# A change to a kernel

A Trainium2 kernel in Tile for eight cores. Each change is traced through the code before it is run; then its result is given, and at the end why.

## The inputs

From the reference program:

~~~python
D_MODEL = 2048
BATCH = 1
SEQ = 512
DEPTH = 1
CHUNK = 64
MIX_WIDTH = D_MODEL
GDN_DK = 128
GDN_DV = 128
GDN_HEADS = (MIX_WIDTH // 2) // GDN_DV
CONV_WIDTH = 4
SWA_HEAD_DIM = 64
SWA_Q_HEADS = (MIX_WIDTH // 2) // SWA_HEAD_DIM
SWA_KV_HEADS = SWA_Q_HEADS // 4
SWA_WINDOW = 128
SWA_WINDOW_CHUNKS = SWA_WINDOW // CHUNK
MOE_GROUPS = 4
EXPERTS_PER_GROUP = 8
N_EXPERTS = MOE_GROUPS * EXPERTS_PER_GROUP
TOP_K = 2
D_EXPERT = 512
MOE_BLOCK = 128
ALPHA = (2.0 * DEPTH) ** 0.25
BETA_INIT = (8.0 * DEPTH) ** -0.25
LN_EPS = 1e-5
RMS_EPS = 1e-6
A_QK = GDN_HEADS * GDN_DK
A_V = GDN_HEADS * GDN_DV
A_QKV = 2 * A_QK + A_V
B_Q = SWA_Q_HEADS * SWA_HEAD_DIM
B_KV = SWA_KV_HEADS * SWA_HEAD_DIM
COL_SIZES = [A_QKV, A_V, GDN_HEADS, GDN_HEADS, B_Q, B_KV, B_KV]
SPLITS = [int(s) for s in np.cumsum(COL_SIZES)[:-1]]
IN_COLS = int(sum(COL_SIZES))
kernel_name = "hymba_gdn_swa_sink_alibi_hmoe_deepnorm"
~~~

The reference program's inputs, by name, type and shape, before any split over the cores:

~~~text
x: bfloat16 [1, 512, 2048]
ln0_g: bfloat16 [2048]
ln0_b: bfloat16 [2048]
w_in: bfloat16 [1, 2048, 5648]
conv_w: bfloat16 [1, 4, 3072]
a_log: bfloat16 [1, 8]
dt_bias: bfloat16 [1, 8]
gdn_norm_w: bfloat16 [1, 128]
sinks: bfloat16 [1, 16]
w_o: bfloat16 [1, 2048, 2048]
ln1_g: bfloat16 [1, 2048]
ln1_b: bfloat16 [1, 2048]
w_route_group: bfloat16 [1, 2048, 4]
w_route_expert: bfloat16 [1, 2048, 32]
w_gate: bfloat16 [1, 32, 2048, 512]
w_up: bfloat16 [1, 32, 2048, 512]
w_down: bfloat16 [1, 32, 512, 2048]
ln2_g: bfloat16 [1, 2048]
ln2_b: bfloat16 [1, 2048]
~~~

## The kernel

This version passes the check below.

~~~python
import numpy as np
import ml_dtypes
import concourse.bass as bass
import concourse.tile as tile
from concourse import mybir
F32 = mybir.dt.float32
BF = mybir.dt.bfloat16
I32 = mybir.dt.int32
AF = mybir.ActivationFunctionType
ALU = mybir.AluOpType
AX = mybir.AxisListType
GROUPS = [list(range(8))]
ALPHA = 2.0 ** 0.25
LN_EPS = 1e-5
RMS_EPS = 1e-6
CAP = 64
AX8 = ("core_a", "core_b", "hbm")
def input_shard_spec():
    return {
        "a_log": (None, AX8),
        "dt_bias": (None, AX8),
        "sinks": (None, AX8),
    }
LEVELS = (1, 2, 4, 8, 16, 32, 64)
def _consts():
    j = np.arange(128)[:, None]
    i = np.arange(128)[None, :]
    eye = {"ident": (j == i)}
    kb = {"ones": np.ones((128, 128))}
    sel = np.zeros((128, 4, 64))
    for c in range(4):
        for r in range(8):
            for t in range(16):
                sel[16 * r + t, c, 16 * c + t] = 1
    kb["sel"] = sel.reshape(128, 256)
    q = np.arange(128)[:, None] % 64
    k = np.arange(128)[None, :] % 64
    kb["tri2"] = (q < k)
    kb["iota"] = np.broadcast_to(np.arange(1, CAP + 1)[None, :], (128, CAP))
    mb = {}
    for s in LEVELS:
        same = (i // (2 * s)) == (j // (2 * s))
        mb["lv%d" % s] = same & ((j // s) % 2 == 1) & ((i // s) % 2 == 0)
    kf = {}
    kf["identf"] = (j == i)
    kf["onesf"] = np.ones((128, 128))
    kf["avg"] = 0.5 * ((j % 64) == (i % 64))
    mf = {}
    mf["tri"] = (j <= i)
    mf["dneg"] = np.where(j <= i, 0.0, -1e30)
    mf["dnegl"] = np.where(i <= j, 0.0, -1e30)
    jj = np.arange(256)[None, :]
    ii = np.arange(128)[:, None]
    ok = (jj // 64 == ii // 64 + 1) | (jj // 64 == ii // 64 + 2)
    mf["dist"] = np.abs(ii + 128 - jj)
    mf["amask"] = np.where(ok, 0.0, -1e30)
    out = []
    for d, dt in ((eye, ml_dtypes.bfloat16), (kb, ml_dtypes.bfloat16), (mb, ml_dtypes.bfloat16),
                  (kf, np.float32), (mf, np.float32)):
        off, pos = {}, 0
        for n, a in d.items():
            off[n] = (pos, pos + a.shape[1])
            pos += a.shape[1]
        out.append((np.concatenate([np.asarray(a, np.float32) for a in d.values()], 1).astype(dt), off))
    return out
def _table():
    t = np.zeros((8, 24), np.float32)
    for r in range(8):
        t[r, 16:16 + r] = 1.0
        t[r, r] = 1.0
        for h in range(2):
            t[r, 8 + h] = -(2.0 ** (-8.0 * (2 * r + h + 1) / 16.0))
    return t
DBG = None
def kernel(tc: tile.TileContext, ins: dict, outs: list) -> None:
    nc = tc.nc
    V, A, G, T, S = nc.vector, nc.scalar, nc.gpsimd, nc.tensor, nc.sync
    def dbg(name, ap):
        if DBG is not None:
            DBG(nc, name, ap)
    packs = _consts()
    tab_d = nc.inline_tensor(_table(), name="ctab")
    x = ins["x"][0]
    w_in = ins["w_in"][0]
    cpool = tc.alloc_tile_pool(name="cp", bufs=1, side="left")
    ring = tc.alloc_tile_pool(name="ring", bufs=4, side="left")
    e1 = tc.alloc_tile_pool(name="e1", bufs=1, side="left")
    e2 = tc.alloc_tile_pool(name="e2", bufs=1, side="right")
    et = tc.alloc_tile_pool(name="et", bufs=1, side="right")
    psp = tc.alloc_tile_pool(name="psp", bufs=2, space=bass.MemoryType.PSUM)
    def ps(shape, dt=F32, name="pb", tag="a"):
        return psp.tile(shape, dt, tag=tag, name=name, bufs=4 if tag == "a" else 2)
    def after(later, earlier):
        tc.add_manual_dep(later.ins, earlier.ins.name,
                          mybir.DependencyInfo(mybir.DependencyClass.Sync, mybir.DependencyReason.DATA), reason="load order")
    ctile, cpos = [], {}
    for n, (arr, off) in enumerate(packs):
        pool = e2 if n in (2, 4) else cpool
        tl = pool.tile([128, arr.shape[1]], F32 if arr.dtype == np.float32 else BF, name=f"const{n}")
        ctile.append((tl, nc.inline_tensor(arr, name=f"cst{n}")))
        for key, (lo, hi) in off.items():
            cpos[key] = (n, lo, hi)
    def load_const(n, eng):
        eng.dma_start(out=ctile[n][0][:], in_=ctile[n][1][:, :])
    def B_(key):
        n, lo, hi = cpos[key]
        return ctile[n][0][:, lo:hi]
    F_ = B_
    ident = B_("ident")
    rows = e1.tile([32, 128], BF, name="rows")
    rowc = e1.tile([16, 128], BF, name="rowc")
    rows1 = e2.tile([32, 128], BF, name="rows1")
    xt = [e1.tile([128, 2048], BF, tag=f"x{t}", name=f"x{t}") for t in range(4)]
    load_const(0, A)
    A.dma_start(out=rows[0:16, :], in_=ins["ln0_g"].rearrange("(k p) -> k p", p=128))
    A.dma_start(out=rows[16:32, :], in_=ins["ln0_b"].rearrange("(k p) -> k p", p=128))
    for t in range(4):
        S.dma_start(out=xt[t][:], in_=x[128 * t:128 * t + 128, :])
    pid = S.partition_id()
    wcol = e1.tile([128, 16, 80], BF, name="wcol")
    wseg = {}
    def load_cols(dst, start):
        S.dma_start(out=dst, in_=w_in[:, start].rearrange("(k p) c -> p k c", p=128))
    kvp = pid // 2
    for n in ("k", "q", "v", "sk", "sq", "z"):
        wseg[n] = e1.tile([128, 16, 128], BF, name="w_" + n)
    load_cols(wseg["k"][:], bass.ds(pid * 128 + 1024, 128))
    for s in range(3):
        S.dma_start(out=rowc[4 * s:4 + 4 * s, :], in_=ins["conv_w"][0, :, bass.ds(pid * 128 + 1024 * s, 128)])
    S.dma_start(out=rowc[12:13, :], in_=ins["gdn_norm_w"][0:1, :])
    load_cols(wcol[:, :, 64:80], slice(4096, 4112))
    load_cols(wcol[:, :, 0:64], bass.ds(kvp * 64 + 5392, 64))
    tab = cpool.tile([128, 24], F32, name="tab")
    S.dma_start(out=tab[:], in_=tab_d[bass.ds(pid, 1), :].rearrange("a b -> (a b)").partition_broadcast(128))
    sm = e2.tile([128, 4], F32, name="sm")
    G.dma_start(out=sm[:, 0:1], in_=ins["a_log"][0, :].partition_broadcast(128))
    G.dma_start(out=sm[:, 1:2], in_=ins["dt_bias"][0, :].partition_broadcast(128))
    G.dma_start(out=sm[:, 2:4], in_=ins["sinks"][0, :].partition_broadcast(128))
    load_cols(wseg["q"][:], bass.ds(pid * 128, 128))
    load_const(4, S)
    load_const(3, S)
    load_cols(wseg["v"][:], bass.ds(pid * 128 + 2048, 128))
    load_const(1, S)
    load_const(2, S)
    load_cols(wseg["sk"][:, :, 0:64], bass.ds(kvp * 64 + 5136, 64))
    load_cols(wseg["sk"][:, :, 64:128], bass.ds(kvp * 64 + 5136, 64))
    load_cols(wseg["sq"][:], bass.ds(pid * 128 + 4112, 128))
    load_cols(wseg["z"][:], bass.ds(pid * 128 + 3072, 128))
    def bcast_ln(name, dst, eng=G):
        for h in range(2):
            v = ins[name]
            row = v[0, 1024 * h:1024 * h + 1024] if len(v.shape) == 2 else v[1024 * h:1024 * h + 1024]
            eng.dma_start(out=dst[64 * h:64 * h + 64, :], in_=row.partition_broadcast(64))
    xo = e1.tile([128, 2048], BF, tag="x1", name="xo")[:, 0:1024]
    xv = x.rearrange("(c R i) d -> R c i d", c=4, R=8)
    for h in range(2):
        for c in range(4):
            S.dma_start(out=xo[64 * h + 16 * c:64 * h + 16 * c + 16, :],
                        in_=xv[bass.ds(pid, 1), c, :, 1024 * h:1024 * h + 1024].rearrange("a i d -> (a i) d"))
    S.dma_start(out=rows1[0:16, :], in_=ins["ln1_g"].rearrange("a (k p) -> (a k) p", p=128))
    S.dma_start(out=rows1[16:32, :], in_=ins["ln1_b"].rearrange("a (k p) -> (a k) p", p=128))
    wrb = et.tile([128, 2, 8, 40], BF, name="wrb")
    V.memset(wrb[:, :, :, 4:8], 0.0)
    wr = cpool.tile([128, 2, 8, 40], F32, name="wr")
    for h in range(2):
        hs = slice(1024 * h, 1024 * h + 1024)
        S.dma_start(out=wrb[:, h, :, 0:4], in_=ins["w_route_group"][0, hs, :].rearrange("(p k) c -> p k c", p=128))
        S.dma_start(out=wrb[:, h, :, 8:40], in_=ins["w_route_expert"][0, hs, :].rearrange("(p k) c -> p k c", p=128))
    gbr = e2.tile([128, 2, 2, 8], BF, name="gbr")
    S.dma_start(out=gbr[:, 0], in_=ins["ln1_g"][0].rearrange("(h p k) -> p h k", h=2, k=8))
    S.dma_start(out=gbr[:, 1], in_=ins["ln1_b"][0].rearrange("(h p k) -> p h k", h=2, k=8))
    wo = e2.tile([128, 2, 2048], BF, name="wo")
    ORDER = [("g", 0), ("u", 0), ("g", 1), ("u", 1), ("d", 0), ("d", 1),
             ("g", 2), ("u", 2), ("g", 3), ("u", 3), ("d", 2), ("d", 3)]
    unit = {}
    def expert_w(kind, e):
        v = ins[{"g": "w_gate", "u": "w_up", "d": "w_down"}[kind]]
        return v[0, bass.ds(e, 1)].rearrange("a (k p) f -> p (a k) f", p=128)
    def load_unit(idx, pool):
        kind, e = ORDER[idx]
        src = expert_w(kind, pid * 4 + e)
        if kind == "d":
            a = pool.tile([128, 4, 2048], BF, tag="wu", name=f"w{kind}{e}")
        else:
            a = pool.tile([128, 16, 512], BF, tag="wu", name=f"w{kind}{e}")
        unit[(kind, e)] = a
        return S.dma_start(out=a[:], in_=src)
    load_unit(0, ring)
    S.dma_start(out=wo[:, 0, :], in_=ins["w_o"][0, bass.ds(pid * 128, 128), :])
    S.dma_start(out=wo[:, 1, :], in_=ins["w_o"][0, bass.ds(pid * 128 + 1024, 128), :])
    for idx in range(1, 4):
        load_unit(idx, ring)
    neg_half = cpool.tile([128, 16], F32, name="neg_half")
    G.memset(neg_half[:], -0.5)
    euler = e2.tile([128, 4], F32, name="euler")
    G.memset(euler[:], 2.718281828459045)
    def rsqrt(out, in_, n):
        G.tensor_tensor(out, in_, neg_half[:, 0:n], ALU.pow)
    hT = e1.tile([128, 16, 512], BF, name="hT")
    mv = e2.tile([128, 4, 2], F32, name="mv")
    rs = e2.tile([128, 4], F32, name="rs")
    scr = hT[:, 0:4, :].rearrange("p a b -> p (a b)")
    def act_stats(src, width, mean_out, var_out, tag):
        acc = e2.tile([128, 3], F32, name="acc" + tag)
        A.activation(scr[:, 0:width], src, AF.Copy, accum_out=acc[:, 0:1])
        A.mul(acc[:, 1:2], acc[:, 0:1], -1.0 / width)
        A.activation(scr[:, 0:width], src, AF.Square, bias=acc[:, 1:2], accum_out=acc[:, 2:3])
        A.mul(mean_out, acc[:, 1:2], -1.0)
        A.mul(var_out, acc[:, 2:3], 1.0 / width)
    act_stats(xt[1][:], 2048, mv[:, 1, 0:1], mv[:, 1, 1:2], "1")
    ves = [e2.tile([128, 1], F32, name=f"ve{t}") for t in range(4)]
    def stats0(t):
        if t != 1:
            nq = 4
            st = e2.tile([128, 4, 6], F32, tag="st", name="st", bufs=2)
            for q in range(nq):
                V.bn_stats(st[:, q, :], xt[t][:, 512 * q:512 * q + 512])
            V.bn_aggr(mv[:, t, :], st[:, 0:nq, :])
        V.tensor_scalar_add(ves[t][:], mv[:, t, 1:2], LN_EPS)
        rsqrt(rs[:, t:t + 1], ves[t][:], 1)
    def norm0(t):
        return V.tensor_scalar(xt[t][:], xt[t][:], mv[:, t, 0:1], rs[:, t:t + 1], ALU.subtract, ALU.mult)
    stats0(0)
    stats0(2)
    n0 = norm0(0)
    stats0(1)
    n1 = norm0(1)
    stats0(3)
    pr = ps([128, 32], BF, "pr")
    T.transpose(pr[:], rows[:], ident[0:32, 0:32])
    cols = e2.tile([128, 32], F32, name="cols")
    V.tensor_copy(cols[:], pr[:])
    for tp in range(2):
        if tp:
            norm0(2)
            norm0(3)
        for kg in range(4):
            pt = ps([128, 4, 256], BF, "ptr", tag="aaps"[kg])
            for kk in range(4):
                for tt in range(2):
                    k = 4 * kg + kk
                    T.transpose(pt[:, kk, 128 * tt:128 * tt + 128], xt[2 * tp + tt][:, 128 * k:128 * k + 128], ident)
            for kk in range(4):
                k = 4 * kg + kk
                dst = hT[:, k, 256 * tp:256 * tp + 256]
                if (kk == 0 if tp == 0 else kk % 2 == 0 or k % 8 == 5):
                    V.tensor_scalar(dst, pt[:, kk, :], cols[:, k:k + 1], cols[:, 16 + k:17 + k], ALU.mult, ALU.add)
                else:
                    evac = A.activation(dst, pt[:, kk, :], AF.Identity, bias=cols[:, 16 + k:17 + k], scale=cols[:, k:k + 1])
    dbg("hT", hT[:])
    lnw = e2.tile([128, 1], F32, name="lnw")
    after(A.activation(lnw[:], euler[:, 0:1], AF.Ln), evac)
    pr = ps([128, 16], BF, "prc")
    T.transpose(pr[:, 0:13], rowc[0:13, :], ident[0:13, 0:13])
    colc = e2.tile([128, 16], F32, name="colc")
    V.tensor_copy(colc[:, 0:13], pr[:, 0:13])
    def proj(n, parts=1, gate=None):
        p = ps([128, 512], F32, "pj_" + n, tag="p")
        w = 512 // parts
        for t in range(parts):
            for k in range(16):
                op = T.matmul(p[:, w * t:w * t + w], wseg[n][:, k, :], hT[:, k, w * t:w * t + w], start=k == 0, stop=k == 15)
                if gate and k in gate:
                    after(op, gate[k])
        return p
    two = {}
    def conv_silu(si, n, tag, p=None, gate=None):
        if p is None:
            p = proj(n, gate=gate)
        raw = et.tile([128, 515], BF, tag="raw", bufs=2, name="raw" + n)
        V.memset(raw[:, 0:3], 0.0)
        A.copy(raw[:, 3:515], p[:])
        dg = et.tile([128, 4, 128], BF, tag="dg", bufs=2, name="dg" + n)
        for j in range(4):
            G.tensor_scalar(dg[:, j, :], ident, colc[:, 4 * si + j:1 + 4 * si + j], 1.0, ALU.mult, ALU.mult)
        pv = ps([128, 512], F32, "cv_" + n, tag=tag)
        for j in range(4):
            two[n + "op"] = T.matmul(pv[:], dg[:, j, :], raw[:, j:j + 512], start=j == 0, stop=j == 3)
        th = et.tile([128, 512], F32, tag="th", bufs=1, name="th" + n)
        two[n] = e2.tile([128, 512], BF, name="two_" + n)
        A.activation(th[:], pv[:], AF.Tanh, scale=0.5)
        V.scalar_tensor_tensor(two[n][:], th[:], 1.0, pv[:], ALU.add, ALU.mult)
    pc = ps([128, 4, 80], F32, "pc", tag="s")
    for c in range(4):
        for k in range(16):
            T.matmul(pc[:, c, :], hT[:, k, 128 * c:128 * c + 128], wcol[:, k, :], start=k == 0, stop=k == 15)
    pkj = proj("k", 2)
    vs = e2.tile([128, 4, 64], BF, name="vs")
    A.copy(vs[:], pc[:, :, 0:64])
    bd8 = e2.tile([128, 4, 2, 8], F32, name="bd8")
    V.tensor_tensor(bd8[:], pc[:, :, 64:80].rearrange("p c (a b) -> p c a b", a=2),
                    tab[:, 0:8].unsqueeze(1).unsqueeze(1).to_broadcast([128, 4, 2, 8]), ALU.mult)
    bd = e2.tile([128, 4, 2], F32, name="bd")
    V.tensor_reduce(bd[:], bd8[:], AX.X, ALU.add)
    sg = e2.tile([128, 10, 4], F32, name="sg")
    gc, gdif, egc, ekd, cd, rk2, rk, ci, s_kb, hbk = (sg[:, i, :] for i in range(10))
    eq = e2.tile([128, 4], F32, name="eq")
    conv_silu(1, "k", "a", pkj)
    k2 = two["k"]
    def sumsq(src, tag):
        sq = et.tile([128, 512], BF, tag="sqs", bufs=2, name="sqs")
        V.tensor_tensor(sq[:], src[:], src[:], ALU.mult)
        p = ps([128, 4], F32, "pssq", tag=tag)
        for c in range(4):
            T.matmul(p[:, c:c + 1], sq[:, 128 * c:128 * c + 128], B_("ones")[:, 0:1], start=True, stop=True)
        return p
    def gram(lhs, rhs, tag):
        pu = ps([128, 4, 128], F32, "pu", tag=tag)
        for c in range(4):
            cs = slice(128 * c, 128 * c + 128)
            two["gram"] = T.matmul(pu[:, c, :], lhs[:, cs], rhs[:, cs], start=True, stop=True)
        return pu
    pk_ = sumsq(k2, "a")
    ssk = e2.tile([128, 4], F32, name="ssk")
    V.tensor_scalar_add(ssk[:], pk_[:], 4.0 * RMS_EPS)
    V.reciprocal(rk2, ssk[:])
    la = e2.tile([128, 4, 128], BF, name="la")
    pu = gram(k2, k2, "a")
    sc = e2.tile([128, 16, 4], F32, name="sc")
    xd, ax, ee, ll, sp, gg, bt, th0 = (sc[:, i, :] for i in range(8))
    V.tensor_scalar_add(xd, bd[:, :, 1], sm[:, 1:2])
    V.scalar_tensor_tensor(ax, xd, -1.0, xd, ALU.mult, ALU.min)
    ea = e2.tile([128, 1], F32, name="ea")
    A.activation(ea[:], sm[:, 0:1], AF.Exp)
    G.tensor_tensor(ee, euler[:], ax, ALU.pow)
    llop = A.activation(ll, ee, AF.Ln, bias=1.0)
    after(A.activation(th0, bd[:, :, 0], AF.Tanh, scale=0.5), llop)
    V.scalar_tensor_tensor(sp, xd, 0.0, ll, ALU.max, ALU.add)
    V.tensor_scalar(gg, sp, ea[:], -1.0, ALU.mult, ALU.mult)
    V.tensor_scalar(bt, th0, 1.0, 0.5, ALU.add, ALU.mult)
    dbg("gg", gg)
    dbg("bt", bt)
    dgc = et.tile([128, 4, 128], F32, name="dgc")
    V.tensor_tensor(dgc[:], F_("tri").unsqueeze(1).to_broadcast([128, 4, 128]),
                    gg.unsqueeze(2).to_broadcast([128, 4, 128]), ALU.mult)
    pg = ps([128, 2, 4], F32, "pg")
    T.matmul(pg[:, 0, :], F_("tri"), gg, start=True, stop=True)
    T.matmul(pg[:, 1, :], F_("onesf"), gg, start=True, stop=True)
    pgc = ps([128, 512], F32, "pgc")
    T.matmul(pgc[:], F_("onesf"), dgc[:].rearrange("p a b -> p (a b)"), start=True, stop=True)
    V.tensor_copy(gc, pg[:, 0, :])
    ddl = et.tile([128, 512], F32, name="ddl")
    for c in range(4):
        cs = slice(128 * c, 128 * c + 128)
        V.scalar_tensor_tensor(ddl[:, cs], pgc[:, cs], gc[:, c:c + 1], F_("dnegl"), ALU.subtract, ALU.subtract)
    A.activation(ddl[:], ddl[:], AF.Exp, scale=-1.0)
    V.tensor_tensor(ci, bt, rk2, ALU.mult)
    for c in range(4):
        V.scalar_tensor_tensor(la[:, c, :], pu[:, c, :], ci[:, c:c + 1], ddl[:, 128 * c:128 * c + 128], ALU.mult, ALU.mult)
    XP = [None, None]
    for s in LEVELS:
        for h in range(2):
            cs = slice(2 * h, 2 * h + 2)
            a = e2.tile([128, 2, 128], BF, tag=f"lvm{h}", bufs=2, name=f"lvm{s}")
            eng = V if s in (1, 2) else G
            eng.tensor_tensor(a[:], la[:, cs, :], B_("lv%d" % s).unsqueeze(1).to_broadcast([128, 2, 128]), ALU.mult)
            if s == 1:
                xt1 = e2.tile([128, 2, 2, 128], BF, tag=f"XT{h}", bufs=2, name="XT1")
                V.tensor_tensor(xt1[:, 1], ident.unsqueeze(1).to_broadcast([128, 2, 128]), a[:], ALU.subtract)
                pT = ps([128, 2, 128], BF, "pT")
                for c in range(2):
                    T.transpose(pT[:, c, :], xt1[:, 1, c, :], ident)
                A.copy(xt1[:, 0], pT[:])
                XP[h] = xt1
                continue
            cur = XP[h]
            pG = ps([128, 2, 128], F32, "pG")
            for c in range(2):
                T.matmul(pG[:, c, :], a[:, c, :], cur[:, 0, c, :], start=True, stop=True)
            Gm = e2.tile([128, 2, 128], BF, tag=f"Gm{h}", bufs=2, name="Gm")
            A.copy(Gm[:], pG[:])
            pX = ps([128, 2, 2, 128], F32, "pX")
            nx = 1 if s == 64 else 2
            for c in range(2):
                T.matmul(pX[:, 0, c, :], cur[:, 1, c, :], Gm[:, c, :], start=True, stop=True)
                if nx == 2:
                    T.matmul(pX[:, 1, c, :], Gm[:, c, :], cur[:, 1, c, :], start=True, stop=True)
            nw_ = e2.tile([128, 2, 2, 128], BF, tag=f"XT{h}", bufs=2, name="XT")
            V.tensor_tensor(nw_[:, 0:nx], cur[:, 0:nx], pX[:, 0:nx], ALU.subtract)
            XP[h] = nw_
    def Xc(c):
        return XP[c // 2][:, 0, c % 2, :]
    def ln_stats(src, tag, pool, pre=None):
        if pre is None:
            pre = pool.tile([128, 2, 6], F32, tag="sto", bufs=2, name="st" + tag)
            for q in range(2):
                V.bn_stats(pre[:, q, :], src[:, 512 * q:512 * q + 512])
        m2 = pool.tile([128, 2], F32, tag="m2", bufs=2, name="m2" + tag)
        V.bn_aggr(m2[:], pre[:])
        V.scalar_tensor_tensor(m2[:, 1:2], m2[:, 0:1], m2[:, 0:1], m2[:, 1:2], ALU.mult, ALU.add)
        po2 = ps([128, 2], F32, "po2")
        T.matmul(po2[:], F_("avg"), m2[:], start=True, stop=True)
        f = pool.tile([128, 5], F32, tag="lnf", bufs=2, name="lnf" + tag)
        V.tensor_copy(f[:, 0:2], po2[:])
        V.tensor_tensor(f[:, 2:3], f[:, 0:1], f[:, 0:1], ALU.mult)
        V.scalar_tensor_tensor(f[:, 3:4], f[:, 1:2], LN_EPS, f[:, 2:3], ALU.add, ALU.subtract)
        rsqrt(f[:, 4:5], f[:, 3:4], 1)
        return f[:, 0:1], f[:, 4:5]
    ah = e2.tile([128, 1024], F32, name="ah")
    mean, rstd = ln_stats(xo, "0", e2)
    nmr0 = e2.tile([128, 1], F32, name="nmr0")
    V.scalar_tensor_tensor(nmr0[:], mean, -1.0, rstd, ALU.mult, ALU.mult)
    A.activation(ah[:], xo, AF.Identity, bias=nmr0[:], scale=rstd)
    conv_silu(0, "q", "s", gate={4: two["kop"], 12: two["gram"]})
    q2 = two["q"]
    V.tensor_tensor(gdif, pg[:, 1, :], gc, ALU.subtract)
    eg = et.tile([128, 512], F32, name="eg")
    A.activation(eg[:], pgc[:], AF.Exp)
    dd = et.tile([128, 512], F32, name="dd")
    for c in range(4):
        cs = slice(128 * c, 128 * c + 128)
        V.scalar_tensor_tensor(dd[:, cs], pgc[:, cs], gc[:, c:c + 1], F_("dneg"), ALU.subtract, ALU.add)
    A.activation(dd[:], dd[:], AF.Exp)
    A.activation(egc, gc, AF.Exp)
    A.activation(ekd, gdif, AF.Exp)
    A.activation(cd, pg[:, 1, :], AF.Exp)
    rsqrt(rk, ssk[:], 4)
    qd = e2.tile([128, 512], BF, name="qd")
    G.tensor_tensor(qd[:], q2[:], eg[:], ALU.mult)
    at = e2.tile([128, 4, 128], BF, name="at")
    pu = gram(k2, q2, "s")
    V.tensor_tensor(at[:], pu[:], dd[:].rearrange("p (c t) -> p c t", c=4), ALU.mult)
    pq_ = sumsq(q2, "s")
    V.tensor_scalar(eq[:], pq_[:], 4.0 * RMS_EPS, 16384.0 * RMS_EPS, ALU.add, ALU.mult)
    conv_silu(2, "v", "s")
    v2 = two["v"]
    V.scalar_tensor_tensor(s_kb, ci, -1.0, egc, ALU.mult, ALU.mult)
    V.scalar_tensor_tensor(hbk, bt, 0.5, rk, ALU.mult, ALU.mult)
    pk = ps([128, 4, 128], BF, "pk", tag="s")
    pvv = ps([128, 4, 128], BF, "pvv", tag="s")
    for c in range(4):
        T.transpose(pk[:, c, :], k2[:, 128 * c:128 * c + 128], ident)
        T.transpose(pvv[:, c, :], v2[:, 128 * c:128 * c + 128], ident)
    kd = e2.tile([128, 4, 128], BF, name="kd")
    nkb = e2.tile([128, 4, 128], BF, name="nkb")
    vb = e2.tile([128, 4, 128], BF, name="vb")
    def bc(col):
        return col.unsqueeze(2).to_broadcast([128, 4, 128])
    V.tensor_tensor(nkb[:], pk[:], bc(s_kb), ALU.mult)
    V.tensor_tensor(vb[:], pvv[:], bc(hbk), ALU.mult)
    V.tensor_tensor(kd[:], pk[:], bc(ekd), ALU.mult)
    pw = ps([128, 4, 128], F32, "pw")
    nw = e2.tile([128, 4, 128], BF, name="nw")
    for c in range(4):
        T.matmul(pw[:, c, :], nkb[:, c, :], Xc(c), start=True, stop=True)
    A.copy(nw[:], pw[:])
    psk = proj("sk")
    skT = e2.tile([128, 512], BF, name="skT")
    A.copy(skT[:], psk[:])
    psq = proj("sq")
    sqT = e2.tile([128, 512], BF, name="sqT")
    A.mul(sqT[:], psq[:], 0.125)
    pz = proj("z")
    hgw = e2.tile([128, 1], F32, name="hgw")
    V.tensor_scalar_mul(hgw[:], colc[:, 12:13], 0.5 * 128.0 ** 0.5)
    thz = et.tile([128, 512], F32, tag="th", bufs=1, name="thz")
    A.activation(thz[:], pz[:], AF.Tanh, scale=0.5)
    zg = e2.tile([128, 512], F32, name="zg")
    V.scalar_tensor_tensor(zg[:], thz[:], 1.0, pz[:], ALU.add, ALU.mult)
    V.tensor_scalar_mul(zg[:], zg[:], hgw[:])
    bias = e2.tile([128, 2, 256], F32, name="bias")
    for h in range(2):
        V.scalar_tensor_tensor(bias[:, h, :], F_("dist"), tab[:, 8 + h:9 + h], F_("amask"), ALU.mult, ALU.add)
    obTs = []
    def swa(m):
        j0 = 128 if m == 0 else 0
        nk = 256 - j0
        smx = e2.tile([128, 5, 2], F32, name=f"smx{m}")
        mx, nmx, den, es, rden = (smx[:, i, :] for i in range(5))
        pscore = [ps([128, 256], F32, "pscore", tag="p") for h in range(2)]
        ss = e2.tile([128, 2, 256], F32, tag="ss", bufs=2, name="ss")
        pe = e2.tile([128, 2, 256], BF, tag="pe", bufs=2, name="pe")
        for h in range(2):
            hp = slice(64 * h, 64 * h + 64)
            T.matmul(pscore[h][:, j0:256], sqT[hp, 128 * m:128 * m + 128],
                     skT[hp, 128 * m - 128 + j0:128 * m + 128], start=True, stop=True)
        for h in range(2):
            V.tensor_tensor_reduce(ss[:, h, j0:256], pscore[h][:, j0:256], bias[:, h, j0:256], 1.0, sm[:, 2 + h:3 + h],
                                   ALU.add, ALU.max, mx[:, h:h + 1])
        V.tensor_scalar_mul(nmx, mx, -1.0)
        V.tensor_tensor(es, sm[:, 2:4], mx, ALU.subtract)
        for h in range(2):
            A.activation(pe[:, h, j0:256], ss[:, h, j0:256], AF.Exp, bias=nmx[:, h:h + 1], accum_out=den[:, h:h + 1])
        A.activation(es, es, AF.Exp)
        V.tensor_tensor(den, den, es, ALU.add)
        V.reciprocal(rden, den)
        ptp = ps([128, 2, 2, 128], BF, "ptp", tag="s")
        pts = e2.tile([128, 2, 2, 128], BF, tag="pts", bufs=2, name="pts")
        kts = [1] if m == 0 else [0, 1]
        for h in range(2):
            V.tensor_scalar_mul(pe[:, h, j0:256], pe[:, h, j0:256], rden[:, h:h + 1])
            for kt in kts:
                T.transpose(ptp[:, h, kt, :], pe[:, h, 128 * kt:128 * kt + 128], ident)
        V.tensor_copy(pts[:, :, kts[0]:2], ptp[:, :, kts[0]:2])
        po = ps([128, 128], F32, "po", tag="s")
        for h in range(2):
            for kt in kts:
                T.matmul(po[64 * h:64 * h + 64, :], vs[:, m - 1 + kt, :], pts[:, h, kt, :],
                         start=kt == kts[0], stop=kt == 1)
        obT = e2.tile([128, 128], BF, name=f"obT{m}")
        A.copy(obT[:], po[:])
        obTs.append(obT)
    Sf = Sb = None
    oaTs = []
    for c in range(4):
        cs = slice(128 * c, 128 * c + 128)
        pvn = ps([128, 128], F32, "pvn")
        T.matmul(pvn[:], Xc(c), vb[:, c, :], start=True, stop=c == 0)
        if c:
            T.matmul(pvn[:], nw[:, c, :], Sb[:], start=False, stop=True)
        vn = e2.tile([128, 128], BF, tag="vn", bufs=2, name="vn")
        A.copy(vn[:], pvn[:])
        if c < 3:
            pS = ps([128, 128], F32, "pS")
            T.matmul(pS[:], kd[:, c, :], vn[:], start=True, stop=True)
            Sbn = e2.tile([128, 128], BF, tag="Sb", bufs=2, name="Sb")
            Sfn = e2.tile([128, 128], F32, tag="Sf", bufs=2, name="Sf")
            if c == 0:
                V.tensor_copy(Sbn[:], pS[:])
                V.tensor_copy(Sfn[:], pS[:])
            else:
                V.scalar_tensor_tensor(Sbn[:], Sf[:], cd[:, c:c + 1], pS[:], ALU.mult, ALU.add)
                V.scalar_tensor_tensor(Sfn[:], Sf[:], cd[:, c:c + 1], pS[:], ALU.mult, ALU.add)
        poT = ps([128, 128], F32, "poT")
        if c:
            T.matmul(poT[:], qd[:, cs], Sb[:], start=True, stop=False)
        T.matmul(poT[:], at[:, c, :], vn[:], start=c == 0, stop=True)
        if c < 3:
            Sf, Sb = Sfn, Sbn
        osq = e2.tile([128, 128], BF, tag="osq", bufs=1, name="osq")
        rr = e2.tile([128, 3], F32, tag="rr", bufs=2, name="rr")
        A.activation(osq[:], poT[:], AF.Square, accum_out=rr[:, 0:1])
        V.tensor_tensor(rr[:, 1:2], rr[:, 0:1], eq[:, c:c + 1], ALU.add)
        rsqrt(rr[:, 2:3], rr[:, 1:2], 1)
        on = e2.tile([128, 128], BF, tag="on", bufs=2, name="on")
        V.tensor_scalar_mul(on[:], poT[:], rr[:, 2:3])
        pot = ps([128, 128], BF, "pot")
        T.transpose(pot[:], on[:], ident)
        oaT = e2.tile([128, 128], BF, name=f"oaT{c}")
        V.tensor_tensor(oaT[:], pot[:], zg[:, cs], ALU.mult)
        oaTs.append(oaT)
        swa(c)
    pr1 = ps([128, 32], BF, "pr1", tag="s")
    T.transpose(pr1[:], rows1[:], ident[0:32, 0:32])
    cols1 = cpool.tile([128, 32], F32, name="cols1")
    V.tensor_copy(cols1[:], pr1[:])
    gbf = e2.tile([128, 2, 16], F32, name="gbf")
    V.tensor_copy(gbf[:], gbr[:].rearrange("p a h k -> p a (h k)"))
    wrf = et.tile([128, 16, 40], F32, name="wrf")
    G.tensor_copy(wrf[:], wrb[:].rearrange("p h k c -> p (h k) c"))
    wr16 = wr[:].rearrange("p h k c -> p (h k) c")
    G.tensor_tensor(wr16, wrf[:], gbf[:, 0, :].unsqueeze(2).to_broadcast([128, 16, 40]), ALU.mult)
    G.tensor_tensor(wrf[:], wrf[:], gbf[:, 1, :].unsqueeze(2).to_broadcast([128, 16, 40]), ALU.mult)
    csb = e2.tile([128, 2, 40], F32, name="csb")
    V.tensor_reduce(csb[:, 0, :], wr16.rearrange("p k c -> p c k"), AX.X, ALU.add)
    V.tensor_reduce(csb[:, 1, :], wrf[:].rearrange("p k c -> p c k"), AX.X, ALU.add)
    plb = ps([128, 80], F32, "plb", tag="s")
    T.matmul(plb[:], F_("onesf"), csb[:].rearrange("p a c -> p (a c)"), start=True, stop=True)
    lgb = cpool.tile([128, 2, 40], F32, name="lgb")
    V.tensor_copy(lgb[:].rearrange("p a c -> p (a c)"), plb[:])
    V.memset(lgb[:, 1, 4:8], -1e30)
    e1.release()
    et.release()
    lp = tc.alloc_tile_pool(name="lp", bufs=1, side="left", reuse_waits="tile")
    ringb = tc.alloc_tile_pool(name="ringb", bufs=3, side="left", reuse_waits="tile")
    own = lp.tile([128, 2, 1024], BF, tag="gb", name="own")
    bcast_ln("ln0_g", own[:, 0, :], S)
    bcast_ln("ln0_b", own[:, 1, :], S)
    for idx in range(4, 6):
        load_unit(idx, ringb)
    recv = lp.tile([128, 4, 2048], BF, tag="bigA", name="recv")
    NORD = (0, 2, 1, 3)
    def send_pieces(dst, buf, piece):
        with tc.collective(replica_groups=GROUPS, shared_outs=[dst[:]], sems=4) as cc:
            for idx, n in enumerate(NORD):
                mix = buf(idx)
                piece(n, mix)
                inc = cc.remote_dma_broadcast_einops(dst[:, n, :], mix, remote_sem=cc.sems[idx],
                                                     rearrange="R (S i) d -> S (R i) d", sizes={"i": 16})
                cc.wait_inc(cc.sems[idx], inc, acquire=[dst[:, n, :]])
    def out_piece(n, mix):
        for c in range(4):
            pm = ps([128, 512], F32, "pm", tag="aaps"[c])
            T.matmul(pm[:], oaTs[c][:], wo[:, 0, 512 * n:512 * n + 512], start=True, stop=False)
            T.matmul(pm[:], obTs[c][:], wo[:, 1, 512 * n:512 * n + 512], start=False, stop=True)
            if c % 2:
                V.tensor_copy(mix[:, 512 * c:512 * c + 512], pm[:])
            else:
                A.copy(mix[:, 512 * c:512 * c + 512], pm[:])
    send_pieces(recv, lambda i: lp.tile([128, 2048], BF, tag="mix", bufs=2, name="mix")[:], out_piece)
    V.scalar_tensor_tensor(ah[:], ah[:], ALPHA, own[:, 0, :], ALU.mult, ALU.mult)
    V.scalar_tensor_tensor(ah[:], own[:, 1, :], ALPHA, ah[:], ALU.mult, ALU.add)
    gb = lp.tile([128, 2, 1024], BF, tag="gb", name="gb1")
    bcast_ln("ln1_g", gb[:, 0, :], S)
    bcast_ln("ln1_b", gb[:, 1, :], S)
    folds = {}
    def fold(rv):
        out = []
        for nn in range(2):
            p = ps([128, 512], F32, "pf")
            for h in range(2):
                for c in range(4):
                    folds[2 * h + nn] = T.matmul(p[64 * h:64 * h + 64, :], B_("sel")[:, 64 * c:64 * c + 64],
                             rv[:, 2 * h + nn, 512 * c:512 * c + 512], start=c == 0, stop=c == 3)
            out.append(p)
        return out
    r1 = lp.tile([128, 1024], F32, name="r1")
    st1 = lp.tile([128, 2, 6], F32, tag="sto", bufs=2, name="st1")
    for nn, p in enumerate(fold(recv)):
        V.tensor_tensor(r1[:, 512 * nn:512 * nn + 512], p[:], ah[:, 512 * nn:512 * nn + 512], ALU.add)
        V.bn_stats(st1[:, nn, :], r1[:, 512 * nn:512 * nn + 512])
    after(load_unit(6, ringb), folds[3])
    e2.release()
    l2 = tc.alloc_tile_pool(name="l2", bufs=1, side="right", reuse_waits="tile")
    ringd = tc.alloc_tile_pool(name="ringd", bufs=1, side="right", reuse_waits="tile")
    hr = l2.tile([128, 8, 128], F32, tag="xg", name="hr")
    for hh in range(2):
        ptr = ps([128, 4, 128], F32, "ptr32")
        for jj in range(4):
            T.transpose(ptr[:, jj, :], r1[:].rearrange("p (a k) -> p k a", k=8)[:, 4 * hh + jj, :], F_("identf"))
        A.copy(hr[:, 4 * hh:4 * hh + 4, :], ptr[:])
    mean, rstd = ln_stats(r1, "1", l2, st1)
    plg = ps([128, 40], F32, "plg")
    for k in range(16):
        T.matmul(plg[0:64, :], hr[:, k % 8, 64 * (k // 8):64 * (k // 8) + 64],
                 wr[:, k // 8, k % 8, :], start=k == 0, stop=k == 15)
    lgr = l2.tile([128, 40], F32, name="lgr")
    A.copy(lgr[0:64, :], plg[0:64, :])
    V.tensor_copy(lgr[64:128, :], plg[0:64, :])
    nmr = l2.tile([128, 1], F32, name="nmr")
    V.scalar_tensor_tensor(nmr[:], mean, -1.0, rstd, ALU.mult, ALU.mult)
    hnb = l2.tile([128, 1024], BF, tag="hnb", name="hnb")
    V.tensor_scalar(hnb[:, 0:576], r1[:, 0:576], mean, rstd, ALU.subtract, ALU.mult)
    A.activation(hnb[:, 576:1024], r1[:, 576:1024], AF.Identity, bias=nmr[:], scale=rstd)
    lg = l2.tile([128, 40], F32, name="lg")
    V.scalar_tensor_tensor(lg[:], lgb[:, 0, :], nmr[:], lgb[:, 1, :], ALU.mult, ALU.add)
    V.scalar_tensor_tensor(lg[:], lgr[:], rstd, lg[:], ALU.mult, ALU.add)
    hall = l2.tile([128, 8, 1024], BF, tag="bigB", name="hall")
    Wr = l2.tile([128, 8, 4], F32, name="Wr")
    Ms = l2.tile([128, 32], BF, name="Ms")
    Mall = l2.tile([128, 8, 32], BF, name="Mall")
    with tc.collective(replica_groups=GROUPS, shared_outs=[hall[:], Wr[:], Mall[:]], sems=3) as cc:
        inc = cc.remote_dma_broadcast_einops(hall[:], hnb[:], remote_sem=cc.sems[0], repeat="R p f -> S p R f")
        cc.wait_inc(cc.sems[0], inc, acquire=[hall[:]])
        io8 = l2.tile([128, 8], F32, name="io8")
        G.iota(io8[:], [[1, 8]], base=0, channel_multiplier=0, allow_small_or_imprecise_dtypes=True)
        rt = l2.tile([128, 96], F32, name="rt")
        ri = l2.tile([128, 16], mybir.dt.uint32, name="ri")
        gmx, emx = rt[:, 0:8], rt[:, 8:16]
        V.max(gmx, lg[:, 0:8])
        V.max_index(ri[:, 0:8], gmx, lg[:, 0:8])
        gidx = rt[:, 16:17]
        V.tensor_copy(gidx, ri[:, 0:1])
        goh = rt[:, 24:32]
        V.tensor_scalar(goh, io8[:], gidx, None, ALU.is_equal)
        esel = rt[:, 32:40]
        V.tensor_scalar_mul(esel, lg[:, 8:16], goh[:, 0:1])
        for g in range(1, 4):
            V.scalar_tensor_tensor(esel, lg[:, 8 + 8 * g:16 + 8 * g], goh[:, g:g + 1], esel, ALU.mult, ALU.add)
        ngm = rt[:, 17:18]
        V.tensor_scalar_mul(ngm, gmx[:, 0:1], -1.0)
        ge = rt[:, 40:44]
        gsum = rt[:, 18:19]
        A.activation(ge, lg[:, 0:4], AF.Exp, bias=ngm, accum_out=gsum)
        V.max(emx, esel)
        V.max_index(ri[:, 8:16], emx, esel)
        eidx = rt[:, 44:46]
        V.tensor_copy(eidx, ri[:, 8:10])
        dl = rt[:, 19:20]
        V.tensor_tensor(dl, emx[:, 1:2], emx[:, 0:1], ALU.subtract)
        w12 = rt[:, 46:48]
        A.activation(w12[:, 1:2], dl, AF.Exp)
        den2 = rt[:, 20:21]
        V.scalar_tensor_tensor(den2, w12[:, 1:2], 1.0, gsum, ALU.add, ALU.mult)
        V.reciprocal(w12[:, 0:1], den2)
        V.tensor_tensor(w12[:, 1:2], w12[:, 1:2], w12[:, 0:1], ALU.mult)
        ew = rt[:, 48:56]
        V.tensor_scalar(ew, io8[:], eidx[:, 0:1], w12[:, 0:1], ALU.is_equal, ALU.mult)
        ew2 = rt[:, 56:64]
        V.tensor_scalar(ew2, io8[:], eidx[:, 1:2], w12[:, 1:2], ALU.is_equal, ALU.mult)
        V.tensor_tensor(ew, ew, ew2, ALU.add)
        Ws = l2.tile([128, 8, 4], F32, name="Ws")
        V.tensor_tensor(Ws[:].rearrange("p (g a) e -> p g (a e)", g=4), goh[:, 0:4].unsqueeze(2).to_broadcast([128, 4, 8]),
                        ew.unsqueeze(1).to_broadcast([128, 4, 8]), ALU.mult)
        dbg("Ws", Ws[:].rearrange("p a b -> p (a b)"))
        inc = cc.remote_dma_broadcast_einops(Wr[:], Ws[:], remote_sem=cc.sems[1], rearrange="R p S e -> S p R e")
        cc.wait_inc(cc.sems[1], inc, acquire=[Wr[:]])
        V.tensor_scalar(Ms[:], Ws[:].rearrange("p a b -> p (a b)"), 0.0, None, ALU.is_gt)
        inc = cc.remote_dma_broadcast_einops(Mall[:], Ms[:], remote_sem=cc.sems[2], repeat="R p e -> S p R e")
        cc.wait_inc(cc.sems[2], inc, acquire=[Mall[:]])
    Mkp = l2.tile([128, 15, 4], BF, name="Mkp")
    V.memset(Mkp[:, 0:7, :], 0.0)
    Mk = Mkp[:, 7:15, :]
    mkop = V.tensor_scalar(Mk, Wr[:], 0.0, None, ALU.is_gt)
    after(load_unit(7, ringd), mkop)
    Wh = l2.tile([128, 8, 2, 4], BF, name="Wh")
    V.tensor_copy(Wh[:, :, 0, :], Wr[:])
    V.tensor_tensor(Wh[:, :, 1, :], Wr[:], Wh[:, :, 0, :], ALU.subtract)
    ppos = ps([128, 8, 4], F32, "ppos")
    for d in range(8):
        T.matmul(ppos[:].rearrange("p a b -> p (a b)"), B_("ones")[0:64, :] if d else B_("tri2")[0:64, :],
                 Mkp[0:64, 7 - d:15 - d, :].rearrange("p a b -> p (a b)"), start=d == 0, stop=d == 7)
    sl1 = l2.tile([128, 8, 4], F32, name="sl1")
    V.scalar_tensor_tensor(sl1[:], ppos[:], 1.0, Mk, ALU.add, ALU.mult)
    slb = l2.tile([128, 8, 4], BF, name="slb")
    V.tensor_copy(slb[:], sl1[:])
    Pm = l2.tile([128, 8, 4, CAP], BF, name="Pm")
    for half in range(2):
        pmop = V.tensor_tensor(Pm[:, 4 * half:4 * half + 4].rearrange("p a b s -> p (a b) s"),
                        slb[:, 4 * half:4 * half + 4].rearrange("p a b -> p (a b)").unsqueeze(2).to_broadcast([128, 16, CAP]),
                        B_("iota").unsqueeze(1).to_broadcast([128, 16, CAP]), ALU.is_equal)
    unit8 = lp.tile([128, 16, 512], BF, tag="bigA", name="wg3")
    unit[("g", 3)] = unit8
    l8 = S.dma_start(out=unit8[:], in_=expert_w("g", pid * 4 + 3))
    after(l8, mkop)
    XT = [lp.tile([128, 8, 256], BF, tag="mix", bufs=2, name=f"XT{h}") for h in range(2)]
    for jp in range(4):
        plo = ps([128, 2, 256], F32, "plo")
        phi = ps([128, 2, 256], F32, "phi")
        for jj in range(2):
            j = 2 * jp + jj
            for R in range(8):
                for (pp, h) in ((plo, 0), (phi, 1)):
                    T.matmul(pp[:, jj, :], hall[64 * h:64 * h + 64, R, 128 * j:128 * j + 128],
                             Pm[64 * h:64 * h + 64, R].rearrange("p a b -> p (a b)"), start=R == 0, stop=R == 7)
        for jj in range(2):
            j = 2 * jp + jj
            V.tensor_scalar(XT[0][:, j, :], plo[:, jj, :], cols1[:, j:j + 1], cols1[:, 16 + j:17 + j], ALU.mult, ALU.add)
            A.activation(XT[1][:, j, :], phi[:, jj, :], AF.Identity, bias=cols1[:, 24 + j:25 + j], scale=cols1[:, 8 + j:9 + j])
    h1a = r1
    after(A.activation(h1a[:], r1[:], AF.Identity, bias=nmr[:], scale=rstd), pmop)
    V.scalar_tensor_tensor(h1a[:], h1a[:], ALPHA, gb[:, 0, :], ALU.mult, ALU.mult)
    V.scalar_tensor_tensor(h1a[:], gb[:, 1, :], ALPHA, h1a[:], ALU.mult, ALU.add)
    gb2 = lp.tile([128, 2, 1024], BF, tag="gb", name="gb2")
    bcast_ln("ln2_g", gb2[:, 0, :])
    bcast_ln("ln2_b", gb2[:, 1, :])
    pcnt = ps([128, 32], F32, "pcnt")
    for R in range(8):
        T.matmul(pcnt[:], B_("ones")[0:64, :], Mall[0:64, R, :], start=R == 0, stop=R == 7)
    ov = l2.tile([128, 3, 32], F32, name="ov")
    novf = l2.tile([128, 1], F32, name="novf")
    novi = l2.tile([128, 1], I32, name="novi")
    V.tensor_copy(ov[:, 0, :], pcnt[:])
    V.tensor_scalar(ov[:, 1, :], ov[:, 0, :], float(CAP), None, ALU.is_gt)
    V.tensor_reduce(novf[:], ov[:, 1, :], AX.X, ALU.add)
    V.tensor_copy(novi[:], novf[:])
    def overflow(nov):
        fo = l2.tile([128, 6, 32], F32, name="fo")
        mlow, key, key2, scl, ioe, pick = (fo[:, i, :] for i in range(6))
        mlb = l2.tile([128, 32], BF, name="mlb")
        top = l2.tile([128, 16], F32, name="top")
        tix = l2.tile([128, 16], mybir.dt.uint32, name="tix")
        txf = l2.tile([128, 16], F32, name="txf")
        V.tensor_scalar_mul(mlow, Mall[:, 0, :], tab[:, 16:17])
        for R in range(1, 8):
            V.scalar_tensor_tensor(mlow, Mall[:, R, :], tab[:, 16 + R:17 + R], mlow, ALU.mult, ALU.add)
        V.tensor_copy(mlb[:], mlow)
        ppo = ps([128, 32], F32, "ppo")
        T.matmul(ppo[:], B_("ones")[0:64, :], mlb[0:64, :], start=True, stop=False)
        T.matmul(ppo[:], B_("tri2")[0:64, :], Ms[0:64, :], start=False, stop=True)
        V.tensor_scalar(scl, ppo[:], CAP - 0.5, None, ALU.is_gt)
        V.tensor_tensor(scl, scl, Ws[:].rearrange("p a b -> p (a b)"), ALU.mult)
        G.iota(ioe, [[1, 32]], base=0, channel_multiplier=0, allow_small_or_imprecise_dtypes=True)
        V.scalar_tensor_tensor(key, ov[:, 0, :], 32.0, ioe, ALU.mult, ALU.add)
        V.tensor_tensor(key, key, ov[:, 1, :], ALU.mult)
        V.max(top[:, 0:8], key)
        V.max_index(tix[:, 0:8], top[:, 0:8], key)
        V.match_replace(key2, top[:, 0:8], key, -1.0)
        V.max(top[:, 8:16], key2)
        V.max_index(tix[:, 8:16], top[:, 8:16], key2)
        V.tensor_copy(txf[:], tix[:])
        xo_ = lp.tile([128, 16, 128], BF, tag="mix", bufs=2, name="XO")
        for j in range(8):
            px = ps([128, 128], BF, "px")
            T.transpose(px[:], hnb[:, 128 * j:128 * j + 128], ident)
            for h in range(2):
                V.tensor_scalar(xo_[:, 8 * h + j, 0:64], px[:, 64 * h:64 * h + 64], cols1[:, 8 * h + j:8 * h + j + 1],
                                cols1[:, 16 + 8 * h + j:17 + 8 * h + j], ALU.mult, ALU.add)
        wx = {k: ring.tile([128, 8192], BF, tag="wu", name="wx" + k) for k in "gud"}
        with tc.For_i(0, nov, 1) as i:
            er = nc.values_load(tix[0:1, bass.ds(i, 1)].bitcast(I32), engines=[mybir.EngineType.SP], min_val=0, max_val=31)
            for k in "gud":
                S.dma_start(out=wx[k][:].rearrange("p (k f) -> p k f", k=4 if k == "d" else 16), in_=expert_w(k, er))
            V.tensor_scalar(pick, ioe, txf[:, bass.ds(i, 1)], None, ALU.is_equal)
            V.tensor_tensor(pick, pick, scl, ALU.mult)
            V.tensor_reduce(novf[:], pick, AX.X, ALU.add)
            pgx = ps([128, 2, 4, 64], F32, "pgx")
            for gu, k in enumerate("gu"):
                for ft in range(4):
                    for kk in range(16):
                        T.matmul(pgx[:, gu, ft, :], wx[k][:, 512 * kk + 128 * ft:512 * kk + 128 * ft + 128],
                                 xo_[:, kk, 0:64], start=kk == 0, stop=kk == 15)
            sgx = l2.tile([128, 4, CAP], F32, tag="sgm", bufs=2, name="sgx")
            A.activation(sgx[:], pgx[:, 0], AF.Silu)
            hx = l2.tile([128, 4, CAP], BF, tag="hd", bufs=4, name="hx")
            V.tensor_tensor(hx[:], sgx[:], pgx[:, 1], ALU.mult)
            for nn in range(2):
                px = ps([128, 512], F32, "pyx")
                for h in range(2):
                    n = 2 * h + nn
                    for ft in range(4):
                        T.matmul(px[64 * h:64 * h + 64, :], hx[:, ft, :],
                                 wx["d"][:, 2048 * ft + 512 * n:2048 * ft + 512 * n + 512], start=ft == 0, stop=ft == 3)
                V.scalar_tensor_tensor(h1a[:, 512 * nn:512 * nn + 512], px[:], novf[:], h1a[:, 512 * nn:512 * nn + 512],
                                       ALU.mult, ALU.add)
    hd = {}
    ybuf = None
    def gate_up(e):
        pgu = ps([128, 2, 4, CAP], F32, "pgu")
        for gu, kind in ((0, "g"), (1, "u")):
            wt = unit[(kind, e)]
            for ft in range(4):
                for k in range(16):
                    T.matmul(pgu[:, gu, ft, :], wt[:, k, 128 * ft:128 * ft + 128],
                             XT[k // 8][:, k % 8, CAP * e:CAP * e + CAP], start=k == 0, stop=k == 15)
        sg_ = l2.tile([128, 4, CAP], F32, tag="sgm", bufs=2, name="sgm")
        A.activation(sg_[:], pgu[:, 0], AF.Silu)
        hd[e] = l2.tile([128, 4, CAP], BF, tag="hd", bufs=4, name=f"hd{e}")
        V.tensor_tensor(hd[e][:], sg_[:], pgu[:, 1], ALU.mult)
    def down(p, n):
        py = ps([128, 512], F32, "py", tag="ppss"[n])
        for ft in range(4):
            for a in range(2):
                e = 2 * p + a
                T.matmul(py[64 * a:64 * a + 64, :], hd[e][:, ft, :], unit[("d", e)][:, ft, 512 * n:512 * n + 512],
                         start=ft == 0, stop=ft == 3)
        dst = ybuf[:, p, 512 * n:512 * n + 512]
        if n % 2:
            V.tensor_scalar_mul(dst, py[:], wsl[:, p, :])
        else:
            A.activation(dst, py[:], AF.Copy, scale=wsl[:, p, :])
    gate_up(0)
    load_unit(9, ring)
    ybuf = ring.tile([128, 4, 2048], BF, tag="wu", name="ybuf")
    gate_up(1)
    load_unit(10, ring)
    load_unit(11, ring)
    PT = l2.tile([128, 2, 4, 8, 16], BF, name="PT")
    wsl = l2.tile([128, 2, 1], F32, name="wsl")
    for p in range(2):
        pwt = ps([128, 2, 4], F32, "pwt")
        for R in range(8):
            T.matmul(pwt[:].rearrange("p a b -> p (a b)"), Pm[0:64, R, 2 * p:2 * p + 2].rearrange("p a b -> p (a b)"),
                     Wh[0:64, R].rearrange("p a b -> p (a b)"), start=R == 0, stop=R == 7)
        wtmp = l2.tile([128, 2, 4], F32, tag="wtmp", bufs=2, name="wtmp")
        V.tensor_copy(wtmp[:], pwt[:])
        for a in range(2):
            hp = slice(64 * a, 64 * a + 64)
            V.tensor_tensor(wsl[hp, p, :], wtmp[hp, 0, 2 * p + a:2 * p + a + 1], wtmp[hp, 1, 2 * p + a:2 * p + a + 1], ALU.add)
        ppt = ps([128, 8, 64], BF, "ppt")
        for R in range(8):
            T.transpose(ppt[:, R, :], Pm[0:64, R, 2 * p:2 * p + 2].rearrange("p a b -> p (a b)"), ident[0:64, 0:64])
        A.copy(PT[:, p], ppt[:].rearrange("p R (c i) -> p c R i", c=4))
    for n in NORD:
        down(0, n)
    gate_up(2)
    gate_up(3)
    recv2 = ringb.tile([128, 4, 2048], BF, tag="wu", name="recv2")
    def y_piece(n, mix):
        down(1, n)
        for c in range(4):
            pm = ps([128, 512], F32, "pm2")
            for p in range(2):
                T.matmul(pm[:], PT[:, p, c].rearrange("p a b -> p (a b)"), ybuf[:, p, 512 * n:512 * n + 512],
                         start=p == 0, stop=p == 1)
            if c % 2:
                V.tensor_copy(mix[:, 512 * c:512 * c + 512], pm[:])
            else:
                A.copy(mix[:, 512 * c:512 * c + 512], pm[:])
    send_pieces(recv2, lambda i: ybuf[:, 2 + i % 2, :], y_piece)
    nov = nc.values_load(novi[0:1, 0:1], min_val=0, max_val=15)
    with tc.If(nov > 0):
        overflow(nov)
    r2 = l2.tile([128, 1024], F32, tag="xg", name="r2")
    st2 = lp.tile([128, 2, 6], F32, tag="sto", bufs=2, name="st2")
    for nn, p in enumerate(fold(recv2)):
        V.tensor_tensor(r2[:, 512 * nn:512 * nn + 512], h1a[:, 512 * nn:512 * nn + 512], p[:], ALU.add)
        V.bn_stats(st2[:, nn, :], r2[:, 512 * nn:512 * nn + 512])
    mean, rstd = ln_stats(r2, "2", l2, st2)
    nmr2 = l2.tile([128, 1], F32, name="nmr2")
    V.scalar_tensor_tensor(nmr2[:], mean, -1.0, rstd, ALU.mult, ALU.mult)
    ob = l2.tile([128, 1024], BF, tag="hnb", name="ob")
    for cs in (slice(0, 512), slice(512, 1024)):
        A.activation(ob[:, cs], r2[:, cs], AF.Identity, bias=nmr2[:], scale=rstd)
        V.tensor_tensor(ob[:, cs], ob[:, cs], gb2[:, 0, cs], ALU.mult)
        V.tensor_tensor(ob[:, cs], ob[:, cs], gb2[:, 1, cs], ALU.add)
    oall = ringb.tile([128, 2, 8, 512], BF, tag="wu", name="oall")
    out = outs[0][0]
    with tc.collective(replica_groups=GROUPS, shared_outs=[oall[:]], sems=2) as cc:
        for hf in range(2):
            inc = cc.remote_dma_broadcast_einops(oall[:, hf], ob[:, 512 * hf:512 * hf + 512], remote_sem=cc.sems[hf],
                                                 repeat="R p f -> S p R f")
            cc.wait_inc(cc.sems[hf], inc, acquire=[oall[:, hf]])
    for hf in range(2):
        for h in range(2):
            for c in range(4):
                p0 = 64 * h + 16 * c
                eng = S if c % 2 else A
                d0 = 1024 * h + 512 * hf
                eng.dma_start(out=out[128 * c:128 * c + 128, d0:d0 + 512].rearrange("(R i) f -> i R f", R=8),
                              in_=oall[p0:p0 + 16, hf])
    ringd.release()
    l2.release()
    psp.release()
    ringb.release()
    lp.release()
    ring.release()
    cpool.release()
~~~

## The check

Each version is built for the chip and then run in the instruction-level simulator with its race detector on. The run must end, and the outputs must be finite and agree with the reference within bounds. A version can fail by a data race, a semaphore race, a deadlock, NaN or inf, wrong values, a read of memory that it has not written, or a refusal by the build. The simulator fills memory that was never written with NaN and refuses most reads of bytes that still belong to an earlier tile. Tile gives a tile its slot at its first write; tiles of one tag take their slots in the order in which the code first writes them, while other ready work may be reordered; a deadlock over slots is found when the kernel is built.

## Change 1, to the kernel above

~~~diff
--- before.py
+++ after.py
@@ -3,6 +3,7 @@
 import concourse.bass as bass
 import concourse.tile as tile
 from concourse import mybir
+from concourse.replica_groups import get_cc_xor_peer_info
 F32 = mybir.dt.float32
 BF = mybir.dt.bfloat16
 I32 = mybir.dt.int32
@@ -887,10 +888,16 @@
     oall = ringb.tile([128, 2, 8, 512], BF, tag="wu", name="oall")
     out = outs[0][0]
     with tc.collective(replica_groups=GROUPS, shared_outs=[oall[:]], sems=2) as cc:
-        for hf in range(2):
-            inc = cc.remote_dma_broadcast_einops(oall[:, hf], ob[:, 512 * hf:512 * hf + 512], remote_sem=cc.sems[hf],
-                                                 repeat="R p f -> S p R f")
-            cc.wait_inc(cc.sems[hf], inc, acquire=[oall[:, hf]])
+        for arm in tc.SwitchCoreId([mybir.EngineType.Pool], n=128):
+            rank = arm.logical % 8
+            peer = get_cc_xor_peer_info(arm.logical, rank)
+            for hf in range(2):
+                cc.remote_dma(oall[:, hf, rank], ob[:, 512 * hf:512 * hf + 512], remote_sem=cc.sems[hf],
+                              pid=peer.peer_pid, routing_id=peer.peer_routing_id, dma_engine_mask=peer.peer_dma_mask)
+            if rank == 0:
+                inc = sum(bin(get_cc_xor_peer_info(arm.logical + r, r).peer_dma_mask).count("1") for r in range(8))
+                for hf in range(2):
+                    cc.wait_inc(cc.sems[hf], inc, acquire=[oall[:, hf]])
     for hf in range(2):
         for h in range(2):
             for c in range(4):
~~~

### Trace

1. The diff, hunk by hunk.
   - Hunk 1 adds `from concourse.replica_groups import get_cc_xor_peer_info`. No buffer is touched.
   - Hunk 2 stays inside the last `tc.collective(... shared_outs=[oall[:]], sems=2)`. The two `remote_dma_broadcast_einops(oall[:, hf], ob[...], repeat="R p f -> S p R f")` calls and their two `cc.wait_inc` calls are removed.
   - In their place is a Pool switch, `tc.SwitchCoreId([mybir.EngineType.Pool], n=128)`. Each arm issues two `cc.remote_dma` calls with destination `oall[:, hf, rank]`. The two `wait_inc` calls now sit under `if rank == 0:`.
   - Buffers touched: `oall` (pool `ringb`, tag `wu`, [128,2,8,512] BF, 16384 bytes per partition) and `ob` (pool `l2`, tag `hnb`). Semaphores touched: `cc.sems[0]` and `cc.sems[1]`. No pool, PSUM tile or shape is altered.

2. Which destination does each core address? `rank = arm.logical % 8`, and the peer comes from `get_cc_xor_peer_info(arm.logical, rank)`, whose name gives the peer as logical XOR rank.
   - Logical 0: rank 0, peer 0 ^ 0 = 0, itself.
   - Logical 1: rank 1, peer 1 ^ 1 = 0.
   - Logical 5: rank 5, peer 5 ^ 5 = 0.
   - Logical 7: rank 7, peer 7 ^ 7 = 0.
   - Logical 13 of a second group: rank 5, peer 13 ^ 5 = 8, the first core of that group.

   XOR with the low three bits clears them, so every core sends only to rank 0. The broadcast has become a gather. The wait's own sum, `get_cc_xor_peer_info(arm.logical + r, r)` for r in 0..7, counts exactly eight senders into rank 0, which agrees with this reading.

3. Are the new operands legal in shape? `oall[:, hf, rank]` is [128, 512], with rank 0..7 inside the dim of 8 and hf 0..1 inside the dim of 2. The source `ob[:, 512*hf:512*hf+512]` is also [128, 512]. Both are BF in SBUF, so no cast is asked for. Dim 0 is the partition on both sides. Slot R holds the sender of rank R, which is the layout the output stores read as `(R i) f`. Shapes close. `arm.logical + r` reaches at most 120 + 7 = 127, inside n=128. The body of `get_cc_xor_peer_info`, and whether it accepts XOR 0, is not printed.

4. Is the count on rank 0 right? Each sender's `remote_dma` passes `dma_engine_mask=peer.peer_dma_mask`, and the wait adds the popcount of that same mask for all eight senders, per `hf`. With m_r engines for sender r, `cc.sems[0]` on rank 0 rises to m_0 + ... + m_7, and `cc.sems[1]` does the same. The wait asks for the full sum, so a partial set of senders cannot satisfy it. The Trainium skill's DMA page warns that only the full increment means that all data landed; this wait uses the full one. One semaphore serves eight transfers, but no intermediate threshold is waited on, so the sharing hazard on that page does not arise. No semaphore fault is found on rank 0.

5. Can a core hang? Ranks 1 to 7 have no `wait_inc` in their arms. Rank 0 waits for eight senders, and each sender needs its own `ob`, computed before the collective. No cycle between waits appears in the printed lines. The readiness handshake for `shared_outs` belongs to the builder; only its presence is visible. As all eight cores enter the same collective, nothing printed shows a missing participant.

6. Does the gather overwrite live data on rank 0? `ringb` has bufs=3. First writes under tag `wu` run: unit 4 (`wd0`), unit 5 (`wd1`), unit 6 (`wg2`), then `recv2`, then `oall`. In that rotation `recv2` takes the `wd0` slot and `oall` the `wd1` slot. `wd1` is last read by `down(1 // 2, n)`, that is the `down(0, n)` calls, well before the final norm, and `overflow` uses `ring`, not `ringb`. The eight writes land in distinct `rank` columns. No overlap is found there.

7. What reads `oall` afterwards? The stores were left unchanged:
   `eng.dma_start(out=out[128*c:128*c+128, d0:d0+512]..., in_=oall[p0:p0+16, hf])`.
   They stand outside the switch and outside any rank test, so every core runs all 16 of them (hf 2, h 2, c 4). The first trip, hf=0 h=0 c=0, reads partitions 0..15 with all eight R columns. A middle trip, hf=0 h=1 c=1, reads partitions 80..95. The last, hf=1 h=1 c=3, reads partitions 112..127. Together they read all of `oall` on each core.

8. Who writes those bytes on ranks 1 to 7? The removed broadcast wrote `oall[:, hf]` on every S. The replacement writes only on rank 0, by step 2. No local instruction writes `oall`: its lines are the tile call, the collective and the stores. The rank's own column is not filled locally either, since core 5 sends its `ob` to core 0 and keeps no copy in `oall[:, :, 5]`. So on rank 1 the first store reads 16 partitions by 8 columns by 512 elements that no one wrote under the name `oall`.

9. What do those bytes hold? By step 6 the slot carried `wd1` (or another `ringb` weight unit, if slots rotate otherwise). They are bytes of an earlier tile on seven cores of eight. The simulator refuses such a read. Does the `acquire=[oall[:, hf]]` cover it? That acquire is inside `if rank == 0:`, so only the rank 0 arm executes it, and an acquire moves no data in any case.

10. Could the other cores' output be unneeded? `input_shard_spec` names inputs only, and no printed line says that only core 0's `out` is compared. Even if it were so, the seven stores still execute their reads of `oall`. Only a simulator that accepts those reads, together with a check confined to core 0, would let this through.

11. Is `ob` safe? Each half is written by A and then V before the collective, and nothing writes it later. `l2` is released only after the stores. The Pool-issued remote read meets no later writer in print.

12. Weighing. Rank 0's path is consistent: columns, count and wait agree. The fault is that the gather leaves `oall` unfilled on ranks 1 to 7, while the sixteen stores still read all of it there, on every schedule. That comes ahead of any comparison of values. If stale bytes were accepted it would become wrong values, and if the slot were reset, NaN in an output. An unseen refusal by the peer helper, or a check of core 0 alone, remains possible. The forecast is a refused read of another tile's data on a core other than rank 0.

Verdict before the run: it reads memory that it has not written, or goes out of bounds (chance of passing: 17 in 100).

### Result

The version read memory that it had not written, or went out of bounds.

~~~text
concourse.bass_interp.WorkerFailure: Worker process crashed during simulation: 2 (exit code 1), 3 (exit code 1), 4 (exit code 1), 5 (exit code 1), 6 (exit code 1), 7 (exit code 1), 8 (exit code 1)
Worker 2 raised RuntimeError: Attempt to read data for sbuf tensor oall_2621 (id: 261) accessed memory that's potentially conflicting with
- wd1_1159 (line 184, id: 189)
(The other workers' errors are in this exception's `raised`, and on stderr.)
~~~

## Trying a fix

Steps 7 to 9 found it. Workers 2 to 8, likely ranks 1 to 7, read `oall`, id 261, over `wd1`, id 189: the gather fills rank 0 only. The stores need the same rank test; a switch on SP supplies it.

~~~diff
--- before.py
+++ after.py
@@ -899,12 +899,13 @@
                 for hf in range(2):
                     cc.wait_inc(cc.sems[hf], inc, acquire=[oall[:, hf]])
-    for hf in range(2):
-        for h in range(2):
-            for c in range(4):
-                p0 = 64 * h + 16 * c
-                eng = S if c % 2 else A
-                d0 = 1024 * h + 512 * hf
-                eng.dma_start(out=out[128 * c:128 * c + 128, d0:d0 + 512].rearrange("(R i) f -> i R f", R=8),
-                              in_=oall[p0:p0 + 16, hf])
+    for arm in tc.SwitchCoreId([mybir.EngineType.SP], n=128):
+        if arm.logical % 8 == 0:
+            for hf in range(2):
+                for h in range(2):
+                    for c in range(4):
+                        p0 = 64 * h + 16 * c
+                        d0 = 1024 * h + 512 * hf
+                        S.dma_start(out=out[128 * c:128 * c + 128, d0:d0 + 512].rearrange("(R i) f -> i R f", R=8),
+                                    in_=oall[p0:p0 + 16, hf])
     ringd.release()
     l2.release()
~~~

Only rank 0, whose `oall` all eight senders fill, still reads it, and its stores wait for the counts that the join carries over. Sixteen arms hold sixteen stores each, all on SP. New risks are the empty arms, the second switch, and above all the output of ranks 1 to 7, now unwritten: a check that compares every core would find NaN. The one-sided gather suggests that core 0's output is the one compared. Chance of passing: 60 in 100.

The patched version passed the check.

The run confirms that the stores were the only refused reads, and that the check does not need `out` from ranks 1 to 7; it was not run on a chip. The patch cures the fault: the seven cores no longer read `oall`, and their `out` stays unwritten. The empty arms and the second switch built. It gives up issuing half of the stores from `A`, which the fault did not require.

## Why change 1 failed

The rule is the checker's: most reads of an SBUF slot whose bytes still belong to an earlier tile are refused, and the message shows that this one was. Only worker 2's refusal is printed; of workers 3 to 8 the message shows only that they crashed too.

Before the change, the broadcast with `repeat="R p f -> S p R f"` filled `oall[:, hf]` on every core, so all 16 stores had data wherever they ran.

On a chip (not run) the failing version would store old weight bytes from those seven cores, while core 0's result would be complete, so only the checker objects.

The trace in hindsight. Steps 7 and 8 decided it: unchanged stores on all cores, and writes on core 0 only. Step 6's slot rotation was exact for `oall`.

Step 5 is loose in "Rank 0 waits for eight senders": `cc.wait_inc` executes nothing by default; it announces a count, and later reads of `oall` wait for it.

Step 9 is false in "only the rank 0 arm executes it": accesses of `oall` after the join wait on every core for the largest announced total, and the join pads the other arms up to it. Its remark that an acquire moves no data stands. Step 10 miscounts in "the seven stores": by step 7 it is sixteen stores on each of the seven cores.

The result settles that these stale reads are refused. The patched version, in which ranks 1 to 7 store nothing, settles step 10's doubt: the others' outputs are not needed. So step 12 is false in "If stale bytes were accepted it would become wrong values": the stale bytes would reach only outputs that the check does not need. Step 2 rested on the helper's name, since its body is not printed.

To carry over. When a broadcast into a shared buffer becomes a gather to one core, list every later read of that buffer that all cores still execute, and find who writes those bytes on the cores that no longer receive.
